# A change to a kernel

A Trainium2 kernel in Tile. Each change is traced through the code before it is run; then its result is given, and at the end why.

## The inputs

From the reference program:

~~~python
D_MODEL = 1024
BATCH = 1
SEQ = 2048
DEPTH = 1
DEC_BATCH = 8
DEC_SEQ = 8
PAST_LEN = 16384
PAGE_SIZE = 128
N_META = 16
D_CONV = D_MODEL
CONV_W = 31
D_POOL = D_MODEL
POOL_WINDOWS = (2, 4, 8, 16)
N_POOL_GROUPS = len(POOL_WINDOWS)
POOL_GC = D_POOL // N_POOL_GROUPS
POOL_MAX = max(POOL_WINDOWS)
D_FF = ((8 * D_MODEL // 3 + 127) // 128) * 128
FFN_CONV_W = 3
D_IN = 2 * D_CONV + D_POOL + 2 * D_MODEL
EPS = 1e-6
kernel_name = "hybrid_conformer_pool_convffn_decoder_step"
_first_inputs = setup_inputs
_narrow_inputs = setup_inputs
~~~

The reference program's inputs, by name, type and shape:

~~~text
x_prompt: float32 [1, 2048, 1024]
x_sample: float32 [8, 8, 1024]
state_conv: float32 [1, 8, 30, 1024]
state_pool: float32 [1, 8, 15, 1024]
state_ffn: float32 [1, 8, 2, 5632]
meta_tokens: float32 [16, 1024]
norm1_g: float32 [1, 1024]
w_in: float32 [1, 1024, 5120]
conv_dw: float32 [1, 31, 1024]
conv_b: float32 [1, 1024]
ln_g: float32 [1, 1024]
ln_b: float32 [1, 1024]
w_conv_out: float32 [1, 1024, 1024]
w_pool: float32 [1, 4, 256, 256]
pool_scale: float32 [1, 1024]
w_out: float32 [1, 1024, 1024]
norm2_g: float32 [1, 1024]
w_up: float32 [1, 1024, 5632]
ffn_dw: float32 [1, 3, 5632]
w_down: float32 [1, 2816, 1024]
final_g: float32 [1024]
~~~

## The kernel

This version passes the check below. Parts that the changes do not touch are left out, as marked.

~~~python
import sys
from contextlib import ExitStack
import concourse.bass as bass
import concourse.tile as tile
from concourse import mybir
from concourse._compat import with_exitstack
F32 = mybir.dt.float32
F32R = mybir.dt.float32r
I32 = mybir.dt.int32
AF = mybir.ActivationFunctionType
ALU = mybir.AluOpType
P = 128
D = 1024
KC = D // P
F = 2816
FC = F // P
CW = 31
HC = CW - 1
WINS = (2, 4, 8, 16)
HP = 15
NS = 8
TS = 8
NSAMP = NS * TS
N_META = 16
SEQ = 2048
NP_ALL = N_META + SEQ
EPS = 1e-6
MAGIC = float(0x5F3759DF)
NBLK = 3
SBLK = 2
TOT = NP_ALL + NSAMP
_W = TOT // NBLK // 4 * 4
WIDTHS = [_W + 4 * (i >= NBLK - (TOT - NBLK * _W) // 4) for i in range(NBLK)]
assert sum(WIDTHS) == TOT and all(w % 4 == 0 for w in WIDTHS)
COL0 = [sum(WIDTHS[:i]) for i in range(NBLK)]
NPB = [w - (NSAMP if i == SBLK else 0) for i, w in enumerate(WIDTHS)]
WMAX = max(WIDTHS)
O_N1, O_N2, O_FG, O_CB, O_LG, O_LB, O_PS, O_DW = 0, 8, 16, 24, 32, 40, 48, 56
O_FD = O_DW + KC * CW
O_IC = O_FD + 2 * FC * 3
O_ID = O_IC + 4 * 16
NCST = O_ID + P
S_SLOTS = 52
S_COLS = max(HC + WMAX, WMAX + 2)
W_BUFS = 4
RAW_BUFS = 2
F_GROUPS = (6, 6, 5, 5)
LEAD = 4
SURE = 2
MARGIN = 1.0
LATE = 110.0
AHEAD = 4
RESERVE = 3
SLACK = 0.0
CRIT = -20000.0
Q0 = 4
Q1 = 2
QB = (0, 2)
MID = 1
PRE = True
OWN = 2
POOL_ORDER = (1, 0, 3, 2)
BOTH, FIRST, SECOND = (0, 1), (0,), (1,)
SPLIT = (FIRST, SECOND)
class Pace:
    def __init__(self):
        self.free = dict(pe=0.0, dve=0.0, act=0.0, pool=0.0, dma=0.0)
        self.log = {}
        self.ring = {}
    @staticmethod
    def span(ap):
        return ap.offset, ap.offset + 1 + sum((n - 1) * s for s, n in ap.ap[1:])
    def over(self, ap):
        lo, hi = self.span(ap)
        return [v for (a, b), v in self.log.get(ap.tensor.name, {}).items() if a < hi and lo < b]
    def ready(self, ap, eng=None):
        return max((v[0][0] + (LATE if v[0][1] != eng else 0.0) for v in self.over(ap)), default=0.0)
    def put(self, eng, cost, outs, ins, late=0.0):
        t = self.free[eng]
        for ap in ins:
            t = max(t, self.ready(ap, eng))
        for ap in outs:
            t = max([t] + [e + (LATE if who != eng else 0.0) for v in self.over(ap) for e, who in v])
        self.free[eng] = t + cost * (MARGIN if eng == "dve" else 1.0)
        for k, aps in enumerate((outs, ins)):
            for ap in aps:
                v = self.log.setdefault(ap.tensor.name, {}).setdefault(self.span(ap), [(0.0, ""), (0.0, "")])
                v[k] = max(v[k], (self.free[eng] + late, eng))
    def alloc(self, tag, bufs, ap):
        ring = self.ring.setdefault(tag, [])
        if len(ring) >= bufs:
            old = self.log.get(ring[-bufs], {})
            end = max((max(v) for v in old.values()), default=(0.0, ""))
            self.log.setdefault(ap.tensor.name, {})[self.span(ap)] = [end, (0.0, "")]
        ring.append(ap.tensor.name)
        return ap
class Unit:
    def __init__(self, w, mm, post, needs, wait):
        self.w, self.mm, self.post, self.needs, self.wait = w, mm, post, needs, wait
        self.joined = False
class Task:
    def __init__(self, name, gen):
        self.name, self.gen, self.done, self.cond, self.start, self.after = name, gen, False, None, 0, ()
@with_exitstack
def trunk(ctx: ExitStack, tc: tile.TileContext, A, O):
    nc = tc.nc
    cpool = ctx.enter_context(tc.tile_pool(name="cpool", bufs=1))
    spool = ctx.enter_context(tc.tile_pool(name="spool", bufs=S_SLOTS))
    wpool = ctx.enter_context(tc.tile_pool(name="wpool", bufs=W_BUFS))
    mpool = ctx.enter_context(tc.tile_pool(name="mpool", bufs=2))
    ppool = ctx.enter_context(tc.tile_pool(name="ppool", bufs=4, space=bass.MemoryType.PSUM))
    pace = Pace()
    uid = [0]
    def nm(s):
        uid[0] += 1
        return f"{s}_{uid[0]}"
    def S(cols, dt=F32, what="s"):
        assert cols <= S_COLS
        t = spool.tile([P, cols], dt, tag="s", name=nm(what))
        held.append(t)
        return t
    held = []
    def room(k):
        def ok():
            held[:] = [t for t in held if sys.getrefcount(t) > 3]
            return len(held) + k <= S_SLOTS - RESERVE
        if not ok():
            yield "room", ok
    def PSUM():
        return pace.alloc("ps", 4, ppool.tile([P, 2, 512], F32, tag="ps", name=nm("ps")))
    def size(ap):
        n = 1
        for d in ap.shape[1:]:
            n *= d
        return n
    def tt(out, a, b, op):
        nc.vector.tensor_tensor(out=out, in0=a, in1=b, op=op)
        pace.put("dve", size(out) / 0.96 + 68, [out], [a, b])
    def stt(out, a, s, b, op0, op1):
        nc.vector.scalar_tensor_tensor(out=out, in0=a, scalar=s, in1=b, op0=op0, op1=op1)
        pace.put("dve", size(out) / 0.96 + (68 if isinstance(s, float) else 129), [out], [a, b])
    def ts(out, a, s1, s2, op0, op1=None):
        if op1 is None:
            nc.vector.tensor_scalar(out=out, in0=a, scalar1=s1, scalar2=None, op0=op0)
        else:
            nc.vector.tensor_scalar(out=out, in0=a, scalar1=s1, scalar2=s2, op0=op0, op1=op1)
        pace.put("dve", size(out) / 1.92 + 130, [out], [a])
    def act(out, a, func, **kw):
        nc.scalar.activation(out, a, func, **kw)
        ptr = sum(not isinstance(v, float) for v in kw.values())
        pace.put("act", size(out) / 1.2 + 93 + 93 * ptr + 51 * (a.space == bass.MemoryType.PSUM), [out], [a])
    def pcopy(out, a):
        nc.gpsimd.tensor_copy(out, a)
        pace.put("pool", 220.0, [out], [a])
    def load(out, src):
        nc.sync.dma_start(out=out, in_=src)
        pace.put("dma", size(out) * P * 4 / 340.0, [out], [], late=2000.0)
    def store(dst, src):
        nc.sync.dma_start(out=dst, in_=src)
        pace.put("dma", size(src) * P * 4 / 340.0, [], [src], late=2000.0)
    def mm(out, lhsT, rhs, start, stop, rate=1.0):
        nc.tensor.matmul(out, lhsT=lhsT, rhs=rhs, start=start, stop=stop)
        pace.put("pe", size(out) * rate / 2.4 + 2.5, [out], [lhsT, rhs])
    def split(src, hi, lo):
        act(hi, src, AF.Copy)
        tt(lo, src, hi.bitcast(F32), ALU.subtract)
    cst = cpool.tile([P, NCST], F32, tag="cst", name="cst")
    half = cpool.tile([P, O_FD - O_LG], F32, tag="half", name="half")
    ones = cpool.tile([P, P], F32, tag="ones", name="ones")
    ahist = cpool.tile([P, KC, HC], F32, tag="ahist", name="ahist")
    phist = cpool.tile([P, KC, HP], F32, tag="phist", name="phist")
    hhist = [cpool.tile([P, KC, 2], F32R, tag=f"hhist{i}", name=f"hhist{i}") for i in range(2)]
    uhist = cpool.tile([P, 2 * FC, 2], F32, tag="uhist", name="uhist")
    def col(o):
        return cst[:, o : o + 1]
    def hcol(o):
        return half[:, o - O_LG : o - O_LG + 1]
    def hw(b):
        return WIDTHS[b] // 2
    def cols(b, ts_):
        return ts_[0] * hw(b), (ts_[-1] + 1) * hw(b)
    def sb(ap, b, ts_):
        c0, c1 = cols(b, ts_)
        return ap[:, c0:c1].rearrange("p (a c) -> p a c", a=len(ts_))
    def ps_of(ps, b, ts_, off=0):
        return ps[:, : len(ts_), off : off + hw(b)]
    R = {}
    wq = []
    wsplits = {}
    wstate = {"load": 0, "split": 0, "done": 0}
    def w_loads():
        while wstate["load"] < min(len(wq), wstate["done"] + RAW_BUFS):
            src, n = wq[wstate["load"]][:2]
            raw = pace.alloc("raw", RAW_BUFS, wpool.tile([P, n], F32, tag="raw", name=nm("raw"), bufs=RAW_BUFS))
            load(raw, src)
            wq[wstate["load"]].append(raw)
            wstate["load"] += 1
    def w_split(i):
        while len(wq[i]) < 3:
            yield "cond", lambda: len(wq[i]) > 2
        n, raw = wq[i][1], wq[i][2]
        wh = pace.alloc("wh", W_BUFS, wpool.tile([P, n], F32R, tag="wh", name=nm("wh")))
        wl = pace.alloc("wl", W_BUFS, wpool.tile([P, n], F32R, tag="wl", name=nm("wl")))
        wq[i].append((wh, wl))
        yield "at", max(pace.ready(wh), pace.ready(raw))
        act(wh, raw, AF.Copy)
        yield at(wh)
        tt(wl, raw, wh.bitcast(F32), ALU.subtract)
        wstate["done"] += 1
        w_loads()
    def w_start(first):
        w_loads()
        while wstate["split"] < min(len(wq), first + LEAD):
            j = wstate["split"]
            wsplits[j] = Task(("w", j), w_split(j))
            wstate["split"] += 1
    def w_ahead(i, first):
        w_start(first)
        for j in sorted(wsplits):
            if j > min(i + SURE, first + LEAD - 1):
                break
            t = wsplits.pop(j)
            while not t.done:
                step(t, True)
    def gemm(ps, w, pairs, rng, woff=0):
        wh, wl = w
        last = len(pairs) - 1
        for k, (xh, xl) in enumerate(pairs):
            w0 = woff + k * P
            for i, (c0, c1) in enumerate(rng):
                o = ps[:, i, : c1 - c0]
                mm(o, wl[:, w0 : w0 + P], xh[:, c0:c1], k == 0, False)
                mm(o, wh[:, w0 : w0 + P], xl[:, c0:c1], False, False)
                mm(o, wh[:, w0 : w0 + P], xh[:, c0:c1], False, k == last)
            yield
    def rng(b, ts_, halo=0):
        h = hw(b)
        return [(t * h, (t + 1) * h + halo) for t in ts_]
    def at(ap):
        return "at", pace.ready(ap)
    def rsums(acc, n):
        ps = PSUM()
        k = 1 if n <= 512 else 2
        for t in range(k):
            mm(ps[:, t, : n // k], ones, acc[:, t * (n // k) : (t + 1) * (n // k)], True, True, 4.0)
        return ps[:, :k, : n // k]
    def rstd_of(src, n):
        acc = yield from sumsq(src, n)
        yield at(acc)
        halves = 1 if n <= 512 else 2
        h = n // halves
        at_ = [(t, c) for t in range(halves) for c in [*range(0, h - P + 1, P)] + [h - P] * (h % P > 0)]
        k = len(at_)
        ps = PSUM()
        for j, (t, c) in enumerate(at_):
            mm(ps[:, 0, j : j + 1], acc[:, t * h + c : t * h + c + P], ones[:, :1], True, True, 64.0)
        del acc
        yield at(ps)
        w = mpool.tile([P, 4, 6], F32, tag="rs", name=nm("rs"), bufs=3)
        v, r, m, q = (w[:, i, :k] for i in range(4))
        ts(v, ps[:, 0, :k], EPS, None, ALU.add)
        ts(r.bitcast(I32), v.bitcast(I32), -0.5, MAGIC, ALU.mult, ALU.add)
        tt(m, r, r, ALU.mult)
        stt(m, m, -1.0, v, ALU.mult, ALU.mult)
        ts(q, m, 0.375, 1.25, ALU.mult, ALU.add)
        tt(q, q, m, ALU.mult)
        stt(r, q, 1.875, r, ALU.add, ALU.mult)
        tt(m, r, r, ALU.mult)
        stt(m, m, -0.5, v, ALU.mult, ALU.mult)
        stt(r, m, 1.5, r, ALU.add, ALU.mult)
        for j, (t, c) in enumerate(at_):
            mm(ps[:, t, c : c + P], w[:, 1, j : j + 1].to_broadcast([P, P]), cst[:, O_ID : O_ID + P], True, True, 4.0)
        yield at(ps)
        yield from room(1)
        out = S(n)
        act(out.rearrange("p (a c) -> p a c", a=halves), ps[:, :halves, :h], AF.Copy)
        yield at(out)
        return out
    def sumsq(src, n):
        acc, prev = None, None
        for c in range(KC + 1):
            q = None
            if c < KC:
                s = yield from src(c)
                yield from room(1)
                q = S(n)
                act(q, s, AF.Square)
                del s
            if prev is not None:
                yield at(prev)
                if acc is None:
                    acc = prev
                else:
                    tt(acc, acc, prev, ALU.add)
            prev = q
        return acc
    def x_load(b, c, c0=0, c1=None):
        c1 = WIDTHS[b] if c1 is None else c1
        x = S(c1 - c0)
        load(x, A["x"][c, :, COL0[b] + c0 : COL0[b] + c1])
        return x
    def staggered(first):
        prev = None
        for c in range(KC + 1):
            cur = None
            if c < KC:
                cur = first(c)
                if not isinstance(cur, tuple):
                    cur = yield from cur
            if prev:
# ... lines 311 to 316 left out
    def norm1_first(ts_):
        c0, c1 = cols(0, ts_)
        xs = [x_load(0, c, c0, c1) for c in range(KC)]
        yield at(xs[0])
        def src(c):
            yield
            return xs[c]
        r = yield from rstd_of(src, c1 - c0)
        if ts_[0] == 0:
            R["h", 0] = [(S(WIDTHS[0], F32R), S(WIDTHS[0], F32R)) for _ in range(KC)]
        def first(c):
            stt(xs[c], xs[c], col(O_N1 + c), r, ALU.mult, ALU.mult)
            act(R["h", 0][c][0][:, c0:c1], xs[c], AF.Copy)
            return xs[c], *(x[:, c0:c1] for x in R["h", 0][c])
        yield from staggered(first)
    def norm1_rstd(b):
        W = WIDTHS[b]
        yield from room(3)
        xs = [x_load(b, c) for c in range(2)]
        def src(c):
            x = xs.pop(0)
            if c + 2 < KC:
                xs.append(x_load(b, c + 2))
            yield at(x)
            return x
        R["rstd1", b] = yield from rstd_of(src, W)
    def h_make(b, last):
        while ("rstd1", b) not in R:
            yield "cond", lambda: ("rstd1", b) in R
        W, r = WIDTHS[b], R["rstd1", b]
        xs = []
        h = []
        R["h", b] = h
        def first(c):
            while len(xs) + c < min(c + AHEAD, KC):
                yield from room(1)
                xs.append(x_load(b, len(xs) + c))
            x = xs.pop(0)
            yield at(x)
            stt(x, x, col(O_N1 + c), r, ALU.mult, ALU.mult)
            yield from room(2)
            hi, lo = S(W, F32R), S(W, F32R)
            act(hi, x, AF.Copy)
            h.append((hi, lo))
            return x, hi, lo
        yield from staggered(first)
        if last:
            del R["rstd1", b]
    def past(b, key, c, rows, src, bufs):
        if NPB[b] == WIDTHS[b]:
            return None
        def pre():
            t = mpool.tile([P, NS, rows + TS], F32, tag=key, name=nm(key), bufs=bufs)
            load(t, A[src][c])
            R[key, c] = t
        return pre
    def gate_post(b, c, ts_, ps):
        if ts_[0] == 0:
            R["t", b, c] = S(WIDTHS[b])
        act(sb(R["t", b, c], b, ts_), ps_of(ps, b, ts_), AF.Tanh, scale=0.5)
        yield
# ... lines 378 to 400 left out
    def sample_conv(c):
        ok = lambda: R.get(("a", SBLK, c), (0, 0, 0))[1]
        while not ok():
            yield "cond", ok
        s = R.pop(("sa", c))
        o = mpool.tile([P, NS, TS], F32, tag="sc", name=nm("sc"), bufs=KC)
        k = CW - 1
        act(o, s[:, :, k : k + TS], AF.Identity, scale=col(O_DW + c * CW + k), bias=col(O_CB + c))
        odd = mpool.tile([P, NS, TS], F32, tag="sc2", name=nm("sc2"), bufs=1)
        ts(odd, s[:, :, 1 : 1 + TS], col(O_DW + c * CW + 1), None, ALU.mult)
        yield at(o)
        for k in [0, *range(2, CW - 1)]:
            acc = odd if k % 2 else o
            stt(acc, s[:, :, k : k + TS], col(O_DW + c * CW + k), acc, ALU.mult, ALU.add)
            if k % 2:
                yield
        tt(o, o, odd, ALU.add)
        R["sc", c] = o
# ... lines 419 to 440 left out
    def conv_norm(b):
        W = WIDTHS[b]
        def sums(c):
            if c % 2 == 0:
                yield from conv_pair(b, c)
            yield
            return R["cv", b, c]
        acc = None
        for c in range(KC):
            cv = yield from sums(c)
            if c == 1:
                yield from room(1)
                acc = S(W)
                tt(acc, R["cv", b, 0], cv, ALU.add)
            elif c:
                tt(acc, acc, cv, ALU.add)
        yield at(acc)
        ps = rsums(acc, W)
        del acc
        yield at(ps)
        yield from room(1)
        mu = S(W)
        act(mu.rearrange("p (a c) -> p a c", a=2), ps, AF.Copy)
        def src(c):
            if c == 0:
                yield at(mu)
            cv = R["cv", b, c]
            tt(cv, cv, mu, ALU.subtract)
            yield
            return cv
        R["rstd", b] = yield from rstd_of(src, W)
    def silu(b):
        while ("rstd", b) not in R:
            yield "cond", lambda: ("rstd", b) in R
        W, r = WIDTHS[b], R.pop(("rstd", b))
        R["s", b] = []
        stage = {}
        for c in range(KC + 2):
            if c < KC:
                yield from room(3)
                cv = R.pop(("cv", b, c))
                tt(cv, cv, r, ALU.mult)
                t = S(W)
                act(t, cv, AF.Tanh, scale=hcol(O_LG + c), bias=hcol(O_LB + c))
                act(cv, cv, AF.Identity, scale=hcol(O_LG + c), bias=hcol(O_LB + c))
                stage[c] = (cv, t)
                del cv, t
            if 0 < c <= KC:
                cv, t = stage.pop(c - 1)
                yield at(cv)
                stt(t, t, 1.0, cv, ALU.add, ALU.mult)
                hi, lo = S(W, F32R), S(W, F32R)
                act(hi, t, AF.Copy)
                stage[c - 1] = (t, hi, lo)
                del cv, t, hi, lo
            if c > 1:
                t, hi, lo = stage.pop(c - 2)
                yield at(hi)
                tt(lo, t, hi.bitcast(F32), ALU.subtract)
                R["s", b].append((hi, lo))
                del t, hi, lo
            yield
    def pool_post(b, c, ps):
        W, h, n = WIDTHS[b], hw(b), NPB[b]
        samp = n != W
        g = c // 2
        u = S(HP + n)
        pcopy(u[:, :HP], phist[:, c, :])
        if samp:
            us = R.pop(("su", c))
            act(u[:, HP : HP + h], ps[:, 0, :h], AF.Copy)
            act(u[:, HP + h : HP + n], ps[:, 1, : n - h], AF.Copy)
            act(us[:, :, HP:], ps[:, 1, n - h : h].rearrange("p (a c) -> p a c", a=NS), AF.Copy)
# ... lines 514 to 518 left out
        def window(u):
            cur, step, L = u, 1, u.shape[-1]
            while step < WINS[g]:
                if len(u.shape) == 2:
                    nxt = S(L)
                else:
                    nxt = mpool.tile(list(u.shape), F32, tag="pu2", name=nm("uw"), bufs=2)
                lo = 2 * step - 1
                tt(nxt[..., lo:L], cur[..., lo:L], cur[..., lo - step : L - step], ALU.add)
                cur, step = nxt, 2 * step
            return cur
# ... lines 530 to 537 left out
        if b == 0:
            e = mpool.tile([P, 16], F32, tag="e", name=nm("e"), bufs=2)
            tt(e, cur[:, HP : HP + 16], cst[:, O_IC + 16 * g : O_IC + 16 * g + 16], ALU.mult)
            tt(pf[:, :16], e, u[:, HP : HP + 16], ALU.subtract)
        hi, lo = S(W, F32R), S(W, F32R)
# ... lines 543 to 546 left out
    def wp_post(b, c, ps):
        q = S(WIDTHS[b])
        act(sb(q, b, BOTH), ps_of(ps, b, BOTH), AF.Copy, scale=hcol(O_PS + c))
        R["pb", b, c] = q
        yield
    def gb_post(b, c, ps):
        t = S(WIDTHS[b])
        act(sb(t, b, BOTH), ps_of(ps, b, BOTH), AF.Tanh, scale=0.5)
        yield at(t)
        q = R["pb", b, c]
        stt(q, t, 1.0, q, ALU.add, ALU.mult)
    def ga_post(b, c, ps):
        t = S(WIDTHS[b])
        act(sb(t, b, BOTH), ps_of(ps, b, BOTH), AF.Tanh, scale=0.5)
        R["ta", b, c] = t
        yield
    def co_post(b, c, ps):
        W = WIDTHS[b]
        t, q = R.pop(("ta", b, c)), R.pop(("pb", b, c))
        stt(sb(t, b, BOTH), sb(t, b, BOTH), 1.0, ps_of(ps, b, BOTH), ALU.add, ALU.mult)
        stt(q, t, 0.5, q, ALU.mult, ALU.add)
        hi, lo = S(W, F32R), S(W, F32R)
        act(hi, q, AF.Copy)
        yield at(hi)
        tt(lo, q, hi.bitcast(F32), ALU.subtract)
        R.setdefault(("m", b), []).append((hi, lo))
    def x_again(b):
        for c in range(KC):
            R["x1", b, c] = x_load(b, c)
        yield
    def add_post(b, c, ts_, ps, key):
        x = R["x1", b, c]
        tt(sb(x, b, ts_), sb(x, b, ts_), ps_of(ps, b, ts_), ALU.add)
        if key:
            for t in ts_:
                R[key, b, t] = c + 1
        yield
    def x_part(b, ts_, key):
        c0, c1 = cols(b, ts_)
        def src(c):
            ok = lambda: all(R.get((key, b, t), 0) > c for t in ts_)
            while not ok():
                yield "cond", ok
            x = R["x1", b, c][:, c0:c1]
            yield at(x)
            return x
        return src
    def norm2(b, ts_):
        W, n = WIDTHS[b], NPB[b]
        c0, c1 = cols(b, ts_)
        r = yield from rstd_of(x_part(b, ts_, "x1n"), c1 - c0)
        if ts_[0] == 0:
            R["h2", b] = []
        def first(c):
            yield from room(3)
            t = S(c1 - c0)
            stt(t, R["x1", b, c][:, c0:c1], col(O_N2 + c), r, ALU.mult, ALU.mult)
            if ts_[0] == 0:
                pair = S(W + 2, F32R), S(W + 2, F32R)
                for i in range(2):
                    pcopy(pair[i][:, :2], hhist[i][:, c, :])
                R["h2", b].append(pair)
            hi, lo = (x[:, 2 + c0 : 2 + c1] for x in R["h2", b][c])
            act(hi, t, AF.Copy)
            return t, hi, lo
        yield from staggered(first)
        if ts_[-1] == 1 and b + 1 < NBLK:
            for c in range(KC):
                for i in range(2):
                    pcopy(hhist[i][:, c, :], R["h2", b][c][i][:, n : n + 2])
    def up_conv(b, m, ts_, ps, t):
        W, h, n = WIDTHS[b], hw(b), NPB[b]
        w = [col(O_FD + 3 * m + k) for k in range(3)]
        o = sb(t, b, ts_)
        act(o, ps_of(ps, b, ts_, 2), AF.Copy, scale=w[2])
        samp = n != W and ts_[-1] == 1
        if samp:
            us = R.pop(("sf", m))
            new = ps[:, len(ts_) - 1, 2 + n - h : 2 + h].rearrange("p (a c) -> p a c", a=NS)
            act(us[:, :, 2:], new, AF.Copy)
        yield at(t)
        stt(o, ps_of(ps, b, ts_, 1), w[1], o, ALU.mult, ALU.add)
        stt(o, ps_of(ps, b, ts_, 0), w[0], o, ALU.mult, ALU.add)
        if samp:
            o = t[:, n:].rearrange("p (a c) -> p a c", a=NS)
            ts(o, us[:, :, 2:], w[2], None, ALU.mult)
            stt(o, us[:, :, 1 : 1 + TS], w[1], o, ALU.mult, ALU.add)
            stt(o, us[:, :, 0:TS], w[0], o, ALU.mult, ALU.add)
            store(O["ffn_s"][m], us)
        if b == NBLK - 1 and ts_[-1] == 1:
            act(uhist[:, m, :], ps[:, len(ts_) - 1, n - h : 2 + n - h], AF.Copy)
    def v_post(b, f, ts_, ps):
        if ts_[0] == 0:
            R["v", b, f] = S(WIDTHS[b])
        yield from up_conv(b, f, ts_, ps, R["v", b, f])
    def g_post(b, f, ts_, ps):
        if ts_[0] == 0:
            R["g", b, f] = S(WIDTHS[b])
            R["f", b, f] = S(WIDTHS[b], F32R), S(WIDTHS[b], F32R)
        t, v = R["g", b, f], R["v", b, f]
        yield from up_conv(b, FC + f, ts_, ps, t)
        c0, c1 = cols(b, ts_)
        t, v = t[:, c0:c1], v[:, c0:c1]
        act(t, t, AF.Gelu_apprx_tanh)
        yield at(t)
        tt(v, v, t, ALU.mult)
        hi, lo = (x[:, c0:c1] for x in R["f", b, f])
        act(hi, v, AF.Copy)
        yield at(hi)
        tt(lo, v, hi.bitcast(F32), ALU.subtract)
        if ts_[-1] == 1:
            del R["v", b, f], R["g", b, f]
    def final(b, ts_):
        c0, c1 = cols(b, ts_)
        r = yield from rstd_of(x_part(b, ts_, "x2n"), c1 - c0)
        for c in range(KC):
            x = R["x1", b, c][:, c0:c1]
            stt(x, x, col(O_FG + c), r, ALU.mult, ALU.mult)
            store(O["y"][c, :, COL0[b] + c0 : COL0[b] + c1], x)
            if ts_[-1] == 1:
                del R["x1", b, c]
            yield
    units = []
    tasks = {}
    order = []
    mark = {}
    def W(src):
        wq.append([src, src.shape[1]])
        return len(wq) - 1
    def join(first):
        for u in units[first + 1 :]:
            u.joined = True
    def add_task(name, gen, start=0, after=()):
        tasks[name] = t = Task(name, gen)
        t.start, t.after = start, after
        order.append(t)
    def std_unit(w, pairs, b, ts_, post, needs=(), wait=False, halo=0, pre=None, drop=None):
        box = []
        def mmf(w):
            if pre:
                pre()
            ps = PSUM()
            box.append(ps)
            yield from gemm(ps, w, pairs(), rng(b, ts_, halo))
            if drop:
                del R[drop]
        def after():
            ps = box.pop()
            yield at(ps)
            yield from post(ps)
        units.append(Unit(w, mmf, after, needs, wait))
    def gate(b, c, w, nd, ts_=BOTH):
        std_unit(w, lambda: R["h", b], b, ts_, lambda ps: gate_post(b, c, ts_, ps), nd)
    def value(b, c, w, nd, ts_=BOTH, drop=False):
        std_unit(
            w, lambda: R["h", b], b, ts_, lambda ps: value_post(b, c, ts_, ps), nd,
            pre=past(b, "sa", c, HC, "st_conv", 3), drop=("h", b) if drop else None,
        )
    def w_gate(c):
        return W(A["w_in"][KC + c])
    def w_value(c):
        return W(A["w_in"][c])
    def G_first(own):
        halves = [(("h1", 0, FIRST),), (("h1", 0, SECOND),)]
        ws = [w_gate(0), w_value(0), w_gate(1)]
        for ts_, nd in zip(SPLIT, halves):
            i = len(units)
            gate(0, 0, ws[0], nd, ts_)
            value(0, 0, ws[1], nd, ts_)
            gate(0, 1, ws[2], nd, ts_)
            join(i)
        n0, n1 = halves[1], (("h1", 1),)
        value(0, 1, w_value(1), n0)
        for c in range(2, KC):
            both = c >= own
            w = w_gate(c)
            gate(0, c, w, n0)
            if both:
                gate(1, c, w, n1)
            w = w_value(c)
# ... lines 727 to 732 left out
    def G(b, nd):
        i = len(units)
        gate(b, 0, w_gate(0), nd)
        value(b, 0, w_value(0), nd)
        gate(b, 1, w_gate(1), nd)
        join(i)
        value(b, 1, w_value(1), nd)
        for c in range(2, KC):
            gate(b, c, w_gate(c), nd)
            value(b, c, w_value(c), nd, drop=c == KC - 1)
    def in_unit(b, part, c, post, nd, pre=None, drop=None):
        std_unit(
            W(A["w_in"][part * KC + c]), lambda: R["h", b], b, BOTH, lambda ps: post(b, c, ps), nd, pre=pre, drop=drop
        )
    def PG(b, nd, ga):
        def zp(c):
            in_unit(b, 2, c, pool_post, nd, past(b, "su", c, HP, "st_pool", 3))
        def wp(g):
            box = []
            def mmf(w):
                for d in range(2):
                    ps = PSUM()
                    box.append(ps)
                    yield from gemm(ps, w, [R["p", b, 2 * g + k] for k in range(2)], rng(b, BOTH), d * 2 * P)
                for k in range(2):
                    del R["p", b, 2 * g + k]
            def post():
                for d in range(2):
                    yield from wp_post(b, 2 * g + d, box.pop(0))
# ... lines 762 to 785 left out
    def C(b, nd, ga):
        mark["C", b] = len(units)
        for c in range(KC):
            if ga:
                in_unit(b, 3, c, ga_post, nd, drop=("h", b) if c == KC - 1 else None)
            std_unit(
                W(A["w_co"][c]), lambda: R["s", b], b, BOTH, lambda ps, c=c: co_post(b, c, ps), (("s", b),),
                drop=("s", b) if c == KC - 1 else None,
            )
            if not ga and c == 2:
                join(mark["C", b])
    def WO(b, parts):
        mark["WO", b] = len(units)
        for ts_ in parts:
            for c in range(KC):
                std_unit(
                    W(A["w_out"][c]), lambda: R["m", b], b, ts_,
                    lambda ps, c=c, ts_=ts_: add_post(b, c, ts_, ps, "x1n"), (("x", b),), wait=c == 0,
                    drop=("m", b) if ts_ == parts[-1] and c == KC - 1 else None,
                )
    def up(b, m, w, nd, ts_=BOTH):
        f = m % FC
        std_unit(
            w, lambda: R["h2", b], b, ts_, lambda ps: (g_post if m >= FC else v_post)(b, f, ts_, ps), nd, halo=2,
            pre=past(b, "sf", m, 2, "st_ffn", 3) if ts_[-1] == 1 else None,
            drop=("h2", b) if m == 2 * FC - 1 and ts_[-1] == 1 else None,
        )
    def w_up(m):
        return W(A["w_up"][m])
    def DN(b, f0, f1, parts=(BOTH,)):
        for ts_ in parts:
            for c in range(KC):
                def after(ps, c=c, ts_=ts_):
                    yield from add_post(b, c, ts_, ps, "x2n" if f1 == FC else None)
                    if c == KC - 1 and ts_[-1] == 1:
                        for f in range(f0, f1):
                            del R["f", b, f]
                std_unit(
                    W(A["w_dn"][c][:, f0 * P : f1 * P]), lambda: [R["f", b, f] for f in range(f0, f1)],
                    b, ts_, after, (), c == 0,
                )
    def FF(b, parts, last_parts):
        mark["FF", b] = len(units)
        ws = [w_up(0), w_up(FC), w_up(1)]
        for ts_ in parts:
            i = len(units)
            for m, w in zip((0, FC, 1), ws):
                up(b, m, w, (("h2", b, ts_),), ts_)
            join(i)
        nd = (("h2", b, parts[-1]),)
        f0, pend = 0, None
        for gs in F_GROUPS:
            for f in range(f0, f0 + gs):
                if f > 1:
                    up(b, f, w_up(f), nd)
                if f:
                    up(b, FC + f, w_up(FC + f), nd)
                if f == f0 and pend:
                    DN(b, *pend)
                    pend = None
            pend = (f0, f0 + gs)
            f0 += gs
        mark["up_end", b] = len(units)
        DN(b, *pend, last_parts)
    G_first(OWN)
    PG(0, (("h1", 0, SECOND),), True)
    parts = {0: SPLIT, NBLK - 1: SPLIT}
    for b in range(NBLK):
        if b:
            PG(b, (("h1b", b),), False)
        C(b, (("h1b", b),), b > 0)
        WO(b, parts.get(b, (BOTH,)))
        if 0 < b < NBLK - 1:
            mark["G", b + 1] = len(units)
            G(b + 1, (("h1", b + 1),))
        FF(b, parts.get(b, (BOTH,)), SPLIT if b == NBLK - 1 else (BOTH,))
    add_task(("h1", 0, FIRST), norm1_first(FIRST))
    add_task(("h1", 0, SECOND), norm1_first(SECOND))
    for b in range(NBLK):
        if b + 1 < NBLK:
            add_task(("r1", b + 1), norm1_rstd(b + 1), mark["WO", b] if b else 0)
            add_task(("h1", b + 1), h_make(b + 1, False), mark["WO", b] if b else 0, [("r1", b + 1)])
        if b == 0:
            add_task(("cv", 0), conv_norm(0))
        add_task(("s", b), silu(b), mark["mid", b] if b else mark["C", 0] - 2, [("cv", b)])
        add_task(("x", b), x_again(b), mark["WO", b])
        for ts_ in parts.get(b, (BOTH,)):
            add_task(("h2", b, ts_), norm2(b, ts_))
        for ts_ in SPLIT if b == NBLK - 1 else (BOTH,):
            add_task(("y", b, ts_), final(b, ts_))
        if b + 1 < NBLK:
            add_task(("h1b", b + 1), h_make(b + 1, True), mark["up_end", b], [("r1", b + 1)])
            if b + 1 == SBLK:
                for c in range(KC):
                    add_task(("sc", c), sample_conv(c))
            add_task(("cv", b + 1), conv_norm(b + 1), after=[("sc", c) for c in range(KC)] if b + 1 == SBLK else ())
    now = {"i": 0}
    def step(t, force=False):
        if not force and t.cond is not None and t.cond[0] != "at" and not t.cond[1]():
            return False
        t.cond = None
        try:
            y = next(t.gen)
        except StopIteration:
            t.done = True
            return True
        t.cond = y
        if force and y is not None and y[0] == "cond" and not y[1]():
            raise RuntimeError(f"{t.name} can't be forced")
        return True
    posts = []
    def wait(t):
        return t.cond[1] if t.cond is not None and t.cond[0] == "at" else 0.0
    def under_way():
        posts[:] = [t for t in posts if not t.done]
        for j in [j for j in wsplits if wsplits[j].done]:
            del wsplits[j]
        quiet = any(mark["WO", b] + Q0 <= now["i"] < mark["FF", b] + Q1 for b in QB)
        return (
            posts + [wsplits[j] for j in sorted(wsplits)]
            + [t for t in order if not t.done and t.start <= now["i"] and not (quiet and t.name[0] in ("cv", "sc"))]
        )
    def force(name):
        t = tasks[name]
        for other in t.after:
            force(other)
        free = pace.free
        while not t.done:
            if wait(t) <= free["dve"]:
                step(t, True)
                continue
            live = [o for o in under_way() if o is not t]
            if free["dve"] > free["pe"] - CRIT:
                live = [o for o in live if o.name[0] == "w" or o.name == "post"]
            if any(wait(o) <= free["dve"] and step(o) for o in live):
                continue
            o = min([t] + [o for o in live if free["dve"] < wait(o)], key=wait)
            free["dve"] = wait(o)
            step(o, o is t)
    def flush(keep):
        while len(posts) > keep:
            t = posts.pop(0)
            while not t.done:
                step(t, True)
    def drip():
        free = pace.free
        while free["dve"] < free["pe"] - SLACK:
            live = under_way() if free["act"] < free["pe"] else posts + [wsplits[j] for j in sorted(wsplits)]
            live = [t for t in live if not t.done]
            if any(wait(t) <= free["dve"] and step(t) for t in live):
                continue
            soon = [t for t in live if free["dve"] < wait(t) < free["pe"] - SLACK]
            if not soon:
                break
            t = min(soon, key=wait)
            free["dve"] = wait(t)
            step(t)
    with tc.manual_schedule():
        nc.gpsimd.memset(ones, 1.0 / D)
        if PRE:
            act(ahist[:, 0, :1], ones[:, :1], AF.Gelu_apprx_tanh)
        step(tasks["h1", 0, FIRST], True)
        w_start(0)
        load(cst, A["cst"])
        step(tasks["h1", 0, SECOND], True)
        nc.gpsimd.memset(ahist, 0.0)
        nc.gpsimd.memset(phist, 0.0)
        for i in range(2):
            nc.gpsimd.memset(hhist[i].bitcast(F32), 0.0)
        oldest = [u.w for u in units]
        for i in reversed(range(len(units) - 1)):
            oldest[i] = min(oldest[i], oldest[i + 1])
        i = 0
        while i < len(units):
            now["i"] = i
            e = i + 1
            while e < len(units) and units[e].joined:
                e += 1
            group = units[i:e]
            needs = [name for u in group for name in u.needs]
            flush(0 if group[0].wait or any(not tasks[name].done for name in needs) else 1)
            if i == 0:
                force(needs[0])
                act(half, cst[:, O_LG:O_FD], AF.Copy, scale=0.5)
            w_ahead(max(u.w for u in group), oldest[i])
            for name in needs:
                force(name)
            turns = [u.mm(wq[u.w][3]) for u in group]
            while turns:
                turns = [t for t in turns if next(t, turns) is not turns]
                if len(group) > MID:
                    drip()
            for u in group:
                posts.append(Task("post", u.post()))
            drip()
            i = e
        flush(0)
        for t in order:
            force(t.name)
        o = S(KC * HC).rearrange("p (a c) -> p a c", a=KC)
        act(o, ahist, AF.Copy, scale=0.5)
        store(O["conv_p"], o)
        store(O["pool_p"], phist)
        store(O["ffn_p"], uhist)
_OUTS = {
    "y": (KC, P, TOT),
    "conv_p": (P, KC, HC),
    "pool_p": (P, KC, HP),
    "ffn_p": (P, 2 * FC, 2),
    "conv_s": (KC, P, NS, HC + TS),
    "pool_s": (KC, P, NS, HP + TS),
    "ffn_s": (2 * FC, P, NS, 2 + TS),
}
def kernel(**inputs):
# ... lines 1000 to 1002 left out
    I = {k: np.asarray(v) for k, v in inputs.items()}
    def cols(v):
        return v.reshape(-1, P).T
    def wtiles(w):
        k, n = w.shape
        return np.ascontiguousarray(w.reshape(k // P, P, n // P, P).transpose(2, 1, 0, 3)).reshape(n // P, P, k)
    def state(s, new):
        b, r, c = s.shape
        out = np.zeros((c // P, P, b, r + new), s.dtype)
        out[:, :, :, :r] = s.transpose(2, 0, 1).reshape(c // P, P, b, r)
        return out
# ... lines 1014 to 1020 left out
    cst = np.concatenate(
        [
            cols(I["norm1_g"][0]), cols(I["norm2_g"][0]), cols(I["final_g"]), cols(I["conv_b"][0]),
            cols(I["ln_g"][0]), cols(I["ln_b"][0]), cols(I["pool_scale"][0]),
            I["conv_dw"][0].reshape(CW, KC, P).transpose(2, 1, 0).reshape(P, KC * CW),
            I["ffn_dw"][0].reshape(3, 2 * FC, P).transpose(2, 1, 0).reshape(P, 2 * FC * 3),
# ... lines 1027 to 1046 left out
    A = {k: nc.dram_tensor(f"in_{k}", v.shape, mybir.dt.from_np(v.dtype), kind="ExternalInput").ap() for k, v in arrays.items()}
    O = {k: nc.dram_tensor(f"out_{k}", s, F32, kind="ExternalOutput").ap() for k, s in _OUTS.items()}
# ... lines 1049 to 1055 left out
    def tail_p(t):
        p, c, r_ = t.shape
        return np.ascontiguousarray(t.transpose(2, 1, 0)).reshape(1, 1, r_, c * p)
    def tail_s(t, rows):
        c, p, b, r_ = t.shape
        return np.ascontiguousarray(t[:, :, :, r_ - rows :].transpose(2, 3, 0, 1)).reshape(1, b, rows, c * p)
# ... lines 1062 to 1067 left out
~~~

## The check

Each version is built for the chip and then run in the instruction-level simulator with its race detector on. The run must end, and the outputs must be finite and agree with the reference within bounds. A version can fail by a data race, a semaphore race, a deadlock, NaN or inf, wrong values, a read of memory that it has not written, or a refusal by the build. The simulator fills memory that was never written with NaN and refuses most reads of bytes that still belong to an earlier tile. Tile gives a tile its slot at its first write; tiles of one tag take their slots in the order in which the code first writes them, while other ready work may be reordered; a deadlock over slots is found when the kernel is built.

## Change 1, to the kernel above

~~~diff
--- before.py
+++ after.py
@@ -48,7 +48,7 @@
 LEAD = 4
 SURE = 2
 MARGIN = 1.0
-LATE = 110.0
+LATE = 130.0
 AHEAD = 4
 RESERVE = 3
 SLACK = 0.0
@@ -58,7 +58,15 @@
 QB = (0, 2)
 MID = 1
 PRE = True
-OWN = 2
+LV = 0
+GJ = 2
+R1 = 0
+SMALL = 16
+WFIRST = False
+JOIN = 3
+DEFER = 0
+LAST_GROUPS = (8, 7, 7)
+OWN = 4
 POOL_ORDER = (1, 0, 3, 2)
 BOTH, FIRST, SECOND = (0, 1), (0,), (1,)
 SPLIT = (FIRST, SECOND)
@@ -138,7 +146,7 @@
         pace.put("dve", size(out) / 0.96 + 68, [out], [a, b])
     def stt(out, a, s, b, op0, op1):
         nc.vector.scalar_tensor_tensor(out=out, in0=a, scalar=s, in1=b, op0=op0, op1=op1)
-        pace.put("dve", size(out) / 0.96 + (68 if isinstance(s, float) else 129), [out], [a, b])
+        pace.put("dve", size(out) / 0.96 + (68 if isinstance(s, float) else 129) + SMALL * (size(out) < 128), [out], [a, b])
     def ts(out, a, s1, s2, op0, op1=None):
         if op1 is None:
             nc.vector.tensor_scalar(out=out, in0=a, scalar1=s1, scalar2=None, op0=op0)
@@ -188,8 +196,8 @@
     wq = []
     wsplits = {}
     wstate = {"load": 0, "split": 0, "done": 0}
-    def w_loads():
-        while wstate["load"] < min(len(wq), wstate["done"] + RAW_BUFS):
+    def w_loads(n=RAW_BUFS):
+        while wstate["load"] < min(len(wq), wstate["done"] + n):
             src, n = wq[wstate["load"]][:2]
             raw = pace.alloc("raw", RAW_BUFS, wpool.tile([P, n], F32, tag="raw", name=nm("raw"), bufs=RAW_BUFS))
             load(raw, src)
@@ -713,8 +721,11 @@
             i = len(units)
             gate(0, 0, ws[0], nd, ts_)
             value(0, 0, ws[1], nd, ts_)
+            if GJ == 2:
+                join(i)
             gate(0, 1, ws[2], nd, ts_)
-            join(i)
+            if GJ == 3:
+                join(i)
         n0, n1 = halves[1], (("h1", 1),)
         value(0, 1, w_value(1), n0)
         for c in range(2, KC):
@@ -813,6 +824,7 @@
     def w_up(m):
         return W(A["w_up"][m])
     def DN(b, f0, f1, parts=(BOTH,)):
+        first = len(units)
         for ts_ in parts:
             for c in range(KC):
                 def after(ps, c=c, ts_=ts_):
@@ -824,6 +836,8 @@
                     W(A["w_dn"][c][:, f0 * P : f1 * P]), lambda: [R["f", b, f] for f in range(f0, f1)],
                     b, ts_, after, (), c == 0,
                 )
+                if f1 == FC and c + 1 == JOIN and ts_ == parts[0]:
+                    join(first)
     def FF(b, parts, last_parts):
         mark["FF", b] = len(units)
         ws = [w_up(0), w_up(FC), w_up(1)]
@@ -834,13 +848,14 @@
             join(i)
         nd = (("h2", b, parts[-1]),)
         f0, pend = 0, None
-        for gs in F_GROUPS:
+        groups = LAST_GROUPS if b == NBLK - 1 else F_GROUPS
+        for gs in groups:
             for f in range(f0, f0 + gs):
                 if f > 1:
                     up(b, f, w_up(f), nd)
                 if f:
                     up(b, FC + f, w_up(FC + f), nd)
-                if f == f0 and pend:
+                if f == min(f0 + DEFER, FC - 1) and pend:
                     DN(b, *pend)
                     pend = None
             pend = (f0, f0 + gs)
@@ -863,7 +878,7 @@
     add_task(("h1", 0, SECOND), norm1_first(SECOND))
     for b in range(NBLK):
         if b + 1 < NBLK:
-            add_task(("r1", b + 1), norm1_rstd(b + 1), mark["WO", b] if b else 0)
+            add_task(("r1", b + 1), norm1_rstd(b + 1), mark["WO", b] if b else R1)
             add_task(("h1", b + 1), h_make(b + 1, False), mark["WO", b] if b else 0, [("r1", b + 1)])
         if b == 0:
             add_task(("cv", 0), conv_norm(0))
@@ -901,8 +916,9 @@
         for j in [j for j in wsplits if wsplits[j].done]:
             del wsplits[j]
         quiet = any(mark["WO", b] + Q0 <= now["i"] < mark["FF", b] + Q1 for b in QB)
+        ws = [wsplits[j] for j in sorted(wsplits)]
         return (
-            posts + [wsplits[j] for j in sorted(wsplits)]
+            (ws + posts if WFIRST else posts + ws)
             + [t for t in order if not t.done and t.start <= now["i"] and not (quiet and t.name[0] in ("cv", "sc"))]
         )
     def force(name):
@@ -945,9 +961,23 @@
         if PRE:
             act(ahist[:, 0, :1], ones[:, :1], AF.Gelu_apprx_tanh)
         step(tasks["h1", 0, FIRST], True)
-        w_start(0)
-        load(cst, A["cst"])
-        step(tasks["h1", 0, SECOND], True)
+        if LV == 0:
+            w_start(0)
+            load(cst, A["cst"])
+            step(tasks["h1", 0, SECOND], True)
+        if LV == 1:
+            load(cst, A["cst"])
+            step(tasks["h1", 0, SECOND], True)
+            w_start(0)
+        if LV == 2:
+            w_loads(1)
+            load(cst, A["cst"])
+            step(tasks["h1", 0, SECOND], True)
+            w_start(0)
+        if LV == 3:
+            load(cst, A["cst"])
+            w_start(0)
+            step(tasks["h1", 0, SECOND], True)
         nc.gpsimd.memset(ahist, 0.0)
         nc.gpsimd.memset(phist, 0.0)
         for i in range(2):
~~~

### Trace

1. The diff in order.
   - `LATE` 110 to 130, and `SMALL` in `stt`: these touch only the `Pace` estimates, so the emission order.
   - New constants; `OWN` 2 to 4 shifts the threshold `both = c >= own` in `G_first`.
   - `w_loads(n=RAW_BUFS)`: a parameter replaces the constant in the loop bound (tag `raw`, 2 slots).
   - `G_first`: the `join(i)` moves before the third unit (tag `ps`).
   - `DN`: the first `JOIN`=3 units of the last group are joined (tag `ps`, 4 slots).
   - `FF`: `LAST_GROUPS` (8, 7, 7) for the last block; the test on `DEFER`=0.
   - `R1`=0 replaces a literal 0. `WFIRST` False keeps the task order.
   - The start sequence is selected by `LV`; `LV`=0 keeps the former lines.

2. The estimates. `pace.put` emits no instruction; it steers `drip` and `force`. It moves the times at which tasks are stepped, while each task keeps its own order. No operand changes, so this hunk by itself writes no bytes.

3. `OWN`=4. In the printed part, `both = c >= own` gives `gate(1, c, w, n1)` for c = 4..7 and skips it for c = 2, 3. Its remainder in `G_first` is left out. Fewer block-1 gates are made early, so fewer `R["t", 1, c]` tiles live early; whether the skipped ones are made later is in left-out lines. No finding can rest here.

4. `w_loads`, bound and body. The lines are:
   `while wstate["load"] < min(len(wq), wstate["done"] + n):`
   `src, n = wq[wstate["load"]][:2]`
   The parameter `n` and the unpacked column count share one name. Does the assignment survive into the next evaluation of the bound? Both are the same function local, so it does. In the old version the bound used `RAW_BUFS` and the local `n` was harmless.

5. First call by hand. `W(src)` appends `[src, src.shape[1]]` while units are built, all before `with tc.manual_schedule()`, so `wq` already holds every weight: blocks 0 to 2 of `w_in`, `w_pool`, `w_co`, `w_out`, `w_up`, `w_dn`, hundreds of entries. `w_start(0)` calls `w_loads()` with n=2, load=0, done=0.
   - Trip 1: 0 < min(len, 2). Entry 0 is `A["w_in"][KC + 0]`; `wtiles` gives [128, 1024], so n becomes 1024. Raw tile 0 is loaded and load=1.
   - Trip 2: 1 < min(len, 0 + 1024). Raw tile 1 is loaded, load=2.
   - Trip 3: 2 < min(len, 1024). Here the old code stopped. Now raw tile 2 is loaded, with done still 0.
   - A middle trip, load=100: entry 100 resets n to its own width, several hundred or more columns, so the bound stays far above 100 until a narrow `w_dn` or pool weight appears, and those still have hundreds of columns (a 5-wide `w_dn` group gives 640).
   - The run goes on to hundreds of loads, all before a single `w_split` has been stepped.

6. What raw tile 2 needs. The tag `raw` has `bufs=RAW_BUFS`, 2 slots. Tile 2's first write, its `load`, needs the slot of raw tile 0. The readers of raw tile 0 are `act(wh, raw, AF.Copy)` and `tt(wl, raw, ...)` in `w_split(0)`, and these are emitted only after `w_start` returns. Could they still release it, if the engines merely run ahead? ScalarE and VectorE have their own instruction streams, so splits 0, 1, 2, 3 can run as loads land, if nothing ahead of them on those streams waits for what is issued behind the raw loads. The question becomes what lies behind the loads.

7. Behind the loads on the same queue. `load` issues on `nc.sync`, and the next line of the `LV == 0` branch is `load(cst, A["cst"])`, followed by the x loads of `("h1", 0, SECOND)`. In written order under `manual_schedule`, these are issued after the entire run of weight loads. The sequencer that issues a DMA is where its semaphore wait happens, by the Trainium skill's page on DMA ("DMA engines do not wait on semaphores"); so an unsatisfied wait holds later DMAs of that stream.

8. The loop of waits. `wh` and `wl` have `W_BUFS`=4 slots each. Split 4 writes wh tile 4, which needs wh tile 0 released by its matmuls. Those belong to unit 0, `gate(0, 0, ws[0], ...)`, and read `R["h", 0]`. That is produced by `stt(xs[c], xs[c], col(O_N1 + c), r, ...)`, where `col` reads `cst`. So:
   - raw load 6 waits on split 4 freeing raw tile 4;
   - split 4 waits on wh tile 0;
   - wh tile 0 waits on unit 0's matmuls;
   - those wait on `cst`;
   - `cst` waits behind raw load 6 in the sync stream.
   The circle is closed. More than six raw tiles exist, so it is always reached in this order. Even without running ahead, raw load 2 precedes in written order the only readers that free its slot.

9. Can a reordering save it? If the builder were free to hoist ready DMAs, `load(cst)` could pass the blocked raw loads. The loop is wrapped in `tc.manual_schedule()`, and the code's elaborate emission order (`drip`, `force`) is written to be followed. This leaves a small doubt about the builder only.

10. The other places.
    - `G_first` join: with `GJ`=2, `join(i)` sees units i and i+1, so a group of two; the third is alone. `ps` use drops from three to two per group.
    - `DN` join: with f1 == FC and c == 2, `join(first)` marks units first+1 and first+2. Three weights: `w_ahead` allows up to first+3, within 4 slots of `wh`, and three `ps` tiles fit in 4. `wait` on c == 0 flushes posts first.
    - `LAST_GROUPS` sums to 22 = FC. The widest weight is 8·128 = 1024, as wide as those of `w_in`. Slots when f=8 is done and before `DN`: x1 8, h2 16, f 18, plus a few work tiles, about 44 of 52.
    - `DEFER`=0 gives `min(f0, 21)` = f0, as before. `R1`, `WFIRST` and `LV`=0 reproduce the former behaviour.

11. Weighing. The name collision in `w_loads` emits all weight loads into a two-slot tag ahead of the reads that free it and ahead of `cst`. In emitted order this is certain, and it comes before any value is computed. The joins and groups close. The forecast is a slot deadlock, expected to be found when the kernel is built.

Verdict before the run: it deadlocks (chance of passing: 5 in 100).

### Result

The version deadlocked.

~~~text
DeadlockException: Deadlock detected!
Tile raw_11_102 (needed by I-103, InstDMACopy from kernel.py::164) is waiting for a slot of tag 'raw' of pool 'wpool' (bufs=2); all of that tag's slots are held by raw_10_100, raw_9_98.
If the tiles on a line above must be live at the same time, raise bufs= for their tag or give some of them another tag.
  line 1079, in kernel: with tile.TileContext(nc) as tc:
~~~

## Trying a fix

Steps 4 to 6 found it: the unpacked `n` overwrites the bound's parameter. In the message, `raw_9_98` and `raw_10_100` hold the two slots, and `raw_11_102`, needed by I-103, is trip 3's tile. The parameter needs its own name; `n` must stay the tile's width.

~~~diff
--- before.py
+++ after.py
@@ -197,6 +197,6 @@
     wsplits = {}
     wstate = {"load": 0, "split": 0, "done": 0}
-    def w_loads(n=RAW_BUFS):
-        while wstate["load"] < min(len(wq), wstate["done"] + n):
+    def w_loads(ahead=RAW_BUFS):
+        while wstate["load"] < min(len(wq), wstate["done"] + ahead):
             src, n = wq[wstate["load"]][:2]
             raw = pace.alloc("raw", RAW_BUFS, wpool.tile([P, n], F32, tag="raw", name=nm("raw"), bufs=RAW_BUFS))
~~~

With `ahead` fixed at 2, the first call stops after two raw tiles, and each finished split admits one more. The constants load then follows two weight loads, as before. Hidden risks remain: the `DN` join holds three of four `ps` tiles while other tasks may ask for one, eight-wide groups keep more `s` tiles (about 44 of 52), and `OWN` = 4 rests on left-out lines that likely make the remaining block-1 units. These look bounded, so a pass is likely. Chance of passing: 80 in 100.

The patched version passed the check.

The run confirms that stopping at two raw tiles at the start removes the deadlock (it was not run on a chip). Renaming the parameter to `ahead` cures the fault and gives up nothing of the change. The joins, `LAST_GROUPS` and `OWN` passed together, so none is proven alone; the forecast's remark on `OWN` was a guess at left-out lines. The `LV` branches other than 0, including `w_loads(1)`, were not run.

## Why change 1 failed

A tile takes its slot at its first write, and tiles of one tag are first written in the order of the code. The check's description gives both rules. Under a manual schedule, a loop that fills a tag whose readers are all emitted after it, and need something that the loads' own queue issues after the loop, may make no more trips than the tag has slots.

Before the change, the bound used the constant `RAW_BUFS`, which the unpacking line never rebinds, so `done` alone could raise it.

On a chip. The build stops while the instructions are being ordered, so no program exists and nothing reaches a chip.

The trace in hindsight. Steps 4 to 7 decided it: the shared name, the trips by hand with `done` at 0, and what lies behind the loads on the same queue.

Step 8 closes its circle at raw load 6, later than the build stops. The stop comes at the third raw tile, index 2, which the last sentence of step 8 has right. The chain through `wh` slots and `cst` is not needed. That chain also names only unit 0 as the reader of `wh` tile 0, although `ws[0]` serves the gate of the second half as well.

The result settles the doubt in step 9 about hoisting: it did not save the build. Step 3 rightly drew no finding from left-out lines. The patched version keeps the joins and `LAST_GROUPS` of step 10, and the check passed with them in place.

To carry over. When a constant in a loop bound becomes a parameter, check whether the loop body assigns the same name, and run the bound again after the first trip. Where the loop fills slots of a tag under a manual schedule, compare the trips with `bufs` before the first reader is emitted.
